# A change to a kernel

A Trainium2 kernel in raw Bass. Each change is traced through the code before it is run; then its result is given, and at the end why.

## The inputs

From the reference program:

~~~python
D_MODEL = 2048
BATCH = 1
SEQ = 256
DEPTH = 1
N_BRANCH = 4
BRANCH_W = 1024
POOL_W = BRANCH_W
POOL_WINDOWS = (2, 4, 8, 16)
POOL_GROUPS = len(POOL_WINDOWS)
POOL_GW = POOL_W // POOL_GROUPS
SGU_W = BRANCH_W
SGU_HEADS = 8
SGU_HD = SGU_W // SGU_HEADS
CHUNK = 128
N_Q_HEADS = 16
N_KV_HEADS = 2
Q_PER_KV = N_Q_HEADS // N_KV_HEADS
HEAD_DIM = 64
ATTN_W = N_Q_HEADS * HEAD_DIM
KV_W = N_KV_HEADS * HEAD_DIM
WINDOW = 128
BLOCK = 128
NUM_BUCKETS = 32
MAX_DISTANCE = 128
CONV_W = BRANCH_W
CONV_K = 31
ALPHA = (2 * DEPTH) ** 0.25
BETA = (8 * DEPTH) ** -0.25
LN_EPS = 1e-5
IN_SPLITS = (POOL_W, POOL_W,
             SGU_W, SGU_W, SGU_W,
             ATTN_W, KV_W, KV_W, ATTN_W,
             2 * CONV_W, CONV_W,
             N_BRANCH * D_MODEL)
D_IN = sum(IN_SPLITS)
SPLIT_POINTS = [int(p) for p in np.cumsum(IN_SPLITS)[:-1]]
GRID_W = 64
CTX_LEN = 256
HEAD_DIM_2 = 128
N_GROUPS = 4
HEADS_PER_GROUP = D_MODEL // (N_GROUPS * HEAD_DIM_2)
Q_BLOCK = 128
def setup_inputs(seed=0):
    out = dict(first_inputs(seed))
    for name, value in second_inputs(seed + 1).items():
        if name != "x":
            out[name + "_2"] = value
    return out
def setup_inputs(seed=0):
    import zlib
    import numpy as np
    out = dict(_drawn_inputs(seed))
    spreads = {}
    factors = {'pool_scale': 6.865,
     'sgu_ln_g': 8.0,
     'sgu_ln_b': 8.0,
     'sgu_b': 5.784,
     'attn_sinks': 8.0,
     'rel_bias': 6.721,
     'conv_b': 8.0,
     'conv_ln_g': 8.0,
     'conv_ln_b': 8.0,
     'g_attn_2': 8.0,
     'g_ffn_2': 4.424,
     'na_rpb_2': 8.0,
     'gqa_gq_2': 8.0,
     'gqa_gk_2': 8.0,
     'mla_gq_2': 8.0,
     'mla_gkv_2': 8.0,
     'diff_lq1_2': 3.697,
     'diff_lk1_2': 3.157,
     'diff_lq2_2': 5.384,
     'diff_lk2_2': 8.0,
     'diff_gsub_2': 8.0,
     'g_final_2': 2.735}
    for name, (base, spread) in spreads.items():
        noise = np.random.default_rng([zlib.crc32(name.encode()), seed]).standard_normal(out[name].shape)
        drawn = base * np.exp(spread * noise) if base else spread * noise
        out[name] = jnp.asarray(drawn.astype(out[name].dtype))
    for name, factor in factors.items():
        out[name] = (out[name] * factor).astype(out[name].dtype)
    return out
~~~

## The kernel

This version passes the check below. Parts that the changes do not touch are left out, as marked.

~~~python
import math
from contextlib import ExitStack
import numpy as np
import concourse.bass as bass
from concourse import mybir
F32 = mybir.dt.float32
F32R = mybir.dt.float32r
ALU = mybir.AluOpType
ACT = mybir.ActivationFunctionType
AX = mybir.AxisListType.X
BASE = 16512
KB = 1024
NRAW = 3
NSPL = 5
LEAD = 4
NMAIN = 4
SLACK = 3.0
NF = [0]
RESUME = 0.4
MAXST = 6
RT = [0.26, 0.25, 0.0, 0.1, 0.2, 0.0, 1.2, 0.0, 0.5]
NEG = -1e30
ALPHA = 2 ** 0.25
EPS_LN = 1e-5
EPS_RMS = 1e-6
LAM0 = 0.8 - 0.6 * math.exp(-0.3 * 0)
class DmaSlot:
    def __init__(self, sem):
        self.sem, self.n = sem, 0
class Queues:
    def __init__(self, sems):
        self.sems = sems
        self.cnt = {e: 0 for e in sems}
        self.q = {e: [] for e in sems}
        self.seen = {e: {} for e in sems}
    def _waits(self, e, waits):
        for w in waits:
            if w is None:
                continue
            if isinstance(w, list):
                self._waits(e, w)
                continue
            sem, v = w
            if self.seen[e].get(id(sem), 0) < v:
                self.seen[e][id(sem)] = v
                self.q[e].append(("wait", sem, v))
    def op(self, e, fn, *waits, sig=None):
        self._waits(e, waits)
        if sig is None:
            sig = e != "P"
        if sig:
            self.cnt[e] += 1
            self.q[e].append(("op", fn, self.sems[e], 1))
            return (self.sems[e], self.cnt[e])
        self.q[e].append(("op", fn, None, 0))
        return None
    def dma(self, e, dst, src, slot, *waits):
        self._waits(e, waits)
        slot.n += 16
        self.q[e].append(("op", lambda g: g.dma_start(dst, src), slot.sem, 16))
        return (slot.sem, slot.n)
    def wait(self, e, *waits):
        self._waits(e, waits)
    def run(self, e, eng):
        for item in self.q[e]:
            if item[0] == "wait":
                eng.wait_ge(item[1], item[2])
            else:
                ins = item[1](eng)
                if item[2] is not None:
                    ins.then_inc(item[2], item[3])
def t5_buckets():
    n = np.arange(128)
    nf = np.maximum(n, 1).astype(np.float32)
    large = 16 + (np.log(nf / np.float32(16)) / np.float32(math.log(8)) * np.float32(16)).astype(np.int32)
    return np.where(n < 16, n, np.minimum(large, 31))
# ... lines 77 to 93 left out
    def rope(dim):
        t = np.arange(256)
        row, col = (t // 64).astype(np.float32), (t % 64).astype(np.float32)
        da = dim // 2
        inv = (1.0 / (np.float32(10000.0) ** (np.arange(0, da, 2, dtype=np.float32) / np.float32(da)))).astype(np.float32)
        ang = np.concatenate([row[:, None] * inv, col[:, None] * inv], -1).astype(np.float32)
        co, si = np.cos(ang), np.sin(ang)
        return np.stack([np.concatenate([co, co], -1), np.concatenate([-si, si], -1)], 1).astype(np.float32)
# ... lines 102 to 104 left out
def program(nc, I, out, stage=0, dbg=None):
    ctx = ExitStack()
    with ctx:
        def sem(name):
            return ctx.enter_context(nc.semaphore(name))
        def at(name, off, shape, dt=F32):
            n = 4
            for s in shape[1:]:
                n *= s
            assert off % 32 == 0
            return nc.alloc_sbuf_tensor_at(name, shape, dt, offset=BASE + off)
# ... lines 116 to 124 left out
        oSG = o; o += 4 * KB
        oSW = o; o += 4 * KB
        oEX = o; o += 4 * KB
        oAC = o; o += 4 * KB
# ... lines 129 to 132 left out
        wlo = at("wlo", oLO, [128, NSPL, 2, 512], F32R)
        sg = at("sg", oSG, [128, 2, 512])
        acc = at("acc", oAC, [128, 2, 512])
        sm = [oSM]
        def small(name, shape, dt=F32):
            n = 4
            for s in shape[1:]:
                n *= s
            r = at(name, sm[0], shape, dt)
            sm[0] += -(-n // 32) * 32
            return r
# ... lines 144 to 164 left out
        banks = [ctx.enter_context(nc.psum_tensor(f"pb{i}", [128, 512], F32)) for i in range(8)]
        sems = {e: sem("e" + e) for e in "PVAGS"}
        Q = Queues(sems)
        rawslot = [DmaSlot(sem(f"dw{i}")) for i in range(NRAW)]
        nslots = [0]
        def slot():
            nslots[0] += 1
            return DmaSlot(sem(f"dm{nslots[0]}"))
        def dram(name, shape):
            return nc.dram_tensor(name, shape, F32, kind="Internal").ap()
# ... lines 175 to 178 left out
        def V(fn, *w, n=64, rate=0.96):
            clock["V"] += 0.07 + n / (1e3 * rate)
            return Q.op("V", fn, *w)
        def A(fn, *w, n=64):
            clock["A"] += 0.19 + n / 1.2e3
            return Q.op("A", fn, *w)
        def G(fn, *w): return Q.op("G", fn, *w)
        def P(fn, *w, sig=False): return Q.op("P", fn, *w, sig=sig)
        def act(dst, src, f, *w, **kw):
            return A(lambda e: e.activation(dst, src, f, **kw), *w, n=dst.free_size())
        def copyA(dst, src, *w):
            return act(dst, src, ACT.Copy, *w)
        def copyV(dst, src, *w):
            return V(lambda e: e.tensor_copy(dst, src), *w, n=dst.free_size())
        def tt(dst, a, b, op, *w):
            return V(lambda e: e.tensor_tensor(dst, a, b, op), *w, n=dst.free_size())
        def ts(dst, a, s1, s2, o1, o2, *w):
            return V(lambda e: e.tensor_scalar(dst, a, s1, s2, o1, o2), *w, n=dst.free_size())
        def ts1(dst, a, s1, o1, *w):
            return V(lambda e: e.tensor_scalar(dst, a, s1, None, o1), *w, n=dst.free_size())
        def stt(dst, a, s, b, o1, o2, *w):
            return V(lambda e: e.scalar_tensor_tensor(dst, a, s, b, o1, o2), *w, n=dst.free_size())
        def mm(dst, l, r, start, stop, *w, sig=False):
            clock["P"] += max(64, dst.free_size()) * (1 if l.dtype == F32R else 4) / 2.4e3
            return P(lambda e: e.matmul(dst, l, r, start=start, stop=stop), *w, sig=sig)
        def tr(dst, src, *w, sig=False):
            n = src.shape[0]
            clock["P"] += 0.054
            return P(lambda e: e.transpose(dst, src, ident[0:n, 0:n]), *w, sig=sig)
        def f32(ap):
            return ap.bitcast(F32)
        sidefree = {b: None for b in range(NMAIN, 8)}
        held = set()
        def take():
            while True:
                for b in sidefree:
                    if b not in held:
                        held.add(b)
                        return b
                yield False
        def take_n(n):
            while len(held) + n > len(sidefree):
                yield False
            bs = [b for b in sidefree if b not in held][:n]
            held.update(bs)
            return bs
        def give(b, tok):
            held.discard(b)
            sidefree[b] = tok
        ready = {}
        def rstd(dst, src, scale, eps, *w):
            n = src.shape[1]
            t = ts(dst, src, scale, eps, ALU.mult, ALU.add, *w)
            return G(lambda e: e.tensor_tensor(dst, dst, mhalf[:, 0:n], ALU.pow), t, ready["half"])
# ... lines 233 to 239 left out
        jobs = []
        def gemm(src, kts, ncols, stat, tbs, evac, need=(), ktneed=None, evneed=()):
            j = dict(kts=kts, ncols=ncols, stat=stat, tbs=tbs, evac=evac, need=need, kind="mm",
                     ktneed=ktneed or {}, evneed=evneed)
            jobs.append(j)
            n = len(kts)
            for a in range(0, n, 4):
                c = min(4, n - a)
                r = kts[a] * 128
                assert list(kts[a:a + c]) == list(range(kts[a], kts[a] + c))
                loads.append((src[r:r + c * 128, :], c, ncols))
                for b in range(0, c, 2):
                    d = min(2, c - b)
                    subs.append((len(loads) - 1, b, d, j, a + b, a + b + d == n, b + d == c))
                ada_rate[1] += ada_rate[0]
                while ada_rate[1] >= 1:
                    ada_rate[1] -= 1
                    ada_some(1)
        adaq = []
        ada_rate = [0.0, 0.0]
        def ada(col0, two, fin, need=()):
            j = dict(kind="ada", two=two, fin=fin, col0=col0, need=need)
            for a in range(0, 16, 4):
                adaq.append((j, a))
        def ada_some(n):
            for _ in range(n):
                if adaq:
                    j, a = adaq.pop(0)
                    col0 = j["col0"]
                    loads.append((I["w_ada_2"][0, a * 128:(a + 4) * 128, col0:col0 + 512], 4, 512))
                    subs.append((len(loads) - 1, 0, 4, j, a, a == 12, True))
        emitted_loads = [0]
        def emit_load():
            l = emitted_loads[0]
            if l >= len(loads):
                return
            src, c, n = loads[l]
            s = l % NRAW
            raw_tok[l] = Q.dma("S", raw[:, s, 0:c, 0:n], src.rearrange("(k p) n -> p k n", p=128),
                               rawslot[s], raw_free[s])
            emitted_loads[0] += 1
# ... lines 281 to 320 left out
        def ada_side():
            while True:
                if not adapend:
                    yield False
                    continue
                j = adapend.pop(0)
                yield True
                yield from j["fin"](j)
        def ada_cols(row):
# ... lines 330 to 349 left out
            return fin
        def gate_rows(dst, row, n, key, war, after=()):
            while any(k not in ready for k in after) or ("mod", row, n) not in ready:
                yield False
            b = yield from take()
            tv = [V(lambda e, q=q: e.tensor_scalar(gcol[:, q, :], ones[:, :], mod[:, row, 4 * n + q:4 * n + q + 1],
                                                   None, ALU.mult), ready[("mod", row, n)], gfree[0], n=128)
                  for q in range(4)]
            yield True
            for q in range(4):
                t = mm(banks[b][:, q * 128:(q + 1) * 128], gcol[:, q, :], ident[:, :], True, True, tv, sidefree[b],
                       sig=q == 3)
            gfree[0] = t
            yield True
            tv = copyA(dst, banks[b][:, :], t, war() if war else None)
            give(b, tv)
            ready[key] = tv
            yield True
        gfree = [None]
# ... lines 369 to 387 left out
        def tick():
            for e in "VA":
                clock[e] = max(clock[e], clock["P"])
            for _ in range(MAXST):
                if max(clock["V"], clock["A"]) > clock["P"] + SLACK or not step(False):
                    break
        def drain_need(keys):
            for k in keys:
                n = 0
                while k not in ready:
                    if not step():
                        n += 1
                        if n > 3:
                            raise RuntimeError(f"nothing can bring {k}")
        def toks_of(keys):
            return [ready[k] for k in keys if not isinstance(ready[k], bool)]
        def pe_sub(i):
# ... lines 405 to 408 left out
            if k0 == 0:
                drain_need(j["need"])
                Q.wait("P", toks_of(j["need"]))
                j["banks"] = {}
                for tb in j["tbs"]:
# ... lines 414 to 421 left out
            for kk in range(d):
                kt = j["kts"][k0 + kk]
                if kt in j["ktneed"]:
                    drain_need((j["ktneed"][kt],))
                    Q.wait("P", ready[j["ktneed"][kt]])
                for x, tb in enumerate(j["tbs"]):
                    hi, lo = j["stat"](kt, tb)
                    dst = banks[j["banks"][tb]][:, 0:n]
                    H, L = whi[:, u, kk, 0:n], wlo[:, u, kk, 0:n]
# ... lines 431 to 476 left out
        sgfree = [None, None]
        def ev_copy(dst, war=(), key=None, engine=None):
            def f(tb, ps, t):
                w = toks_of(war)
                eng = engine or ("A" if tb % 2 == 0 else "V")
                r = (copyA if eng == "A" else copyV)(dst(tb), ps, t, w)
                if key:
                    ready.setdefault(key + "_", []).append(r)
                    if len(ready[key + "_"]) == key_n[key]:
                        ready[key] = ready[key + "_"]
                return r
            return f
        key_n = {}
        def note(key, tok):
            ready.setdefault(key + "_", []).append(tok)
            if len(ready[key + "_"]) == key_n[key]:
                ready[key] = ready[key + "_"]
# ... lines 494 to 540 left out
        NPR = r
# ... lines 542 to 667 left out
        def stx(kt, tb):
            return (xh[:, kt, tb * 128:(tb + 1) * 128], xl[:, kt, tb * 128:(tb + 1) * 128])
        def win(c0, n, evac, need=("xT",)):
            gemm(W1[:, c0:c0 + n], list(range(16)), n, stx, (0, 1), evac, need)
# ... lines 672 to 677 left out
        def load_ex(src, *w):
            ext[0] = Q.dma("G", exb[:, :], src.partition_broadcast(128), sex, ready["ex_free"], *w)
            return ext[0]
# ... lines 681 to 707 left out
        key_n.update(a_in=4, a_gt=4)
# ... lines 709 to 763 left out
        key_n.update(v_n=4, u_n=4, u_g=4)
        def layer_norm(x, n, tok, eps, ga, ba):
            toks = []
            for c in range(n // 512):
                toks.append(V(lambda e, c=c: e.bn_stats(st[:, c, :], x[:, c * 512:(c + 1) * 512]), tok, stfree[0]))
            t = V(lambda e: e.bn_aggr(mv[:, :], st[:, 0:n // 512, :].rearrange("p a b -> p (a b)")), toks)
            t = rstd(rs[:, 0:1], mv[:, 1:2], 1.0, eps, t)
            t = ts(x, x, mv[:, 0:1], rs[:, 0:1], ALU.subtract, ALU.mult, t)
            stfree[0] = t
            return t
# ... lines 774 to 828 left out
        def merge(i, key, extra=()):
            key_n["m" + key] = 8
            ready_g = {}
            def sty(kt, tb):
                return (yh[:, kt, tb * 128:(tb + 1) * 128], yl[:, kt, tb * 128:(tb + 1) * 128])
            for n in range(4):
                def evg(tb, ps, t):
                    a = act(sg[:, tb, :], ps, ACT.Sigmoid, t, sgfree[tb])
                    sgfree[tb] = a
                    ready_g[tb] = a
                    return a
                def evb(tb, ps, t, n=n):
                    d = merged[:, tb, n * 512:(n + 1) * 512]
                    if i == 0:
                        r = tt(d, sg[:, tb, :], ps, ALU.mult, t, ready_g[tb], ready["mg_free"])
                    else:
                        r0 = tt(sg[:, tb, :], sg[:, tb, :], ps, ALU.mult, t, ready_g[tb])
                        r = tt(d, d, sg[:, tb, :], ALU.add, r0, ready.get(("mer", n, tb)))
                    ready[("mer", n, tb)] = r
                    sgfree[tb] = r
                    note("m" + key, [r, t])
                    return r
                win(10496 + 2048 * i + 512 * n, 512, evg)
                gemm(I["w_branch"][0, i, :, n * 512:(n + 1) * 512], list(range(8)), 512, sty, (0, 1), evb,
                     ("y" + key, "mg_free"))
# ... lines 854 to 863 left out
        key_n.update(d_v=4, d_n=4, d_g=4)
# ... lines 865 to 930 left out
        key_n.update(c_kv=2, c_q=4, c_g=4)
        def ev_kv(tb, ps, t):
            k = ps[:, 0:128].rearrange("p (k d) -> p k d", k=2)
            w = ready["yB_src"]
            a = copyA(kd[:, tb, :, 0, :], k, t, w)
            a = copyA(kd[:, tb, :, 1, :], k, t, w)
            a = copyA(vv[:, tb, :], ps[:, 128:256], t, w)
            note("c_kv", a)
            return a
# ... lines 940 to 948 left out
        def side_c():
# ... lines 950 to 952 left out
            for fb in range(0, 10, 2):
# ... lines 954 to 961 left out
                for i in range(2):
                    f = fb + i
                    dst = q_n[:, :, f, :] if f < 8 else kd[:, :, f - 8, :, :].rearrange("p t a b -> p t (a b)")
                    tv = copyA(dst, banks[bs[i]][:, 0:256].rearrange("p (t c) -> p t c", t=2), t)
                    give(bs[i], tv)
                    tt_.append(tv)
# ... lines 968 to 973 left out
        def side_c_heads(u):
# ... lines 975 to 980 left out
            for g in (u, u + 2):
                tl = []
                for hp in range(2):
# ... lines 984 to 993 left out
                    for i in range(2):
# ... lines 995 to 997 left out
                        tl.append(stt(pb[:, hh, 0:128], banks[b][:, 0:128], 0.125, band[:, h, 128:256],
                                      ALU.mult, ALU.add, t, tb_, pfree))
                        tv = stt(pb[:, hh, 128:384], banks[b][:, 128:384], 0.125, band[:, h, :],
                                 ALU.mult, ALU.add, t, tb_, pfree)
                        tl.append(tv)
                        give(b, tv)
# ... lines 1004 to 1018 left out
                yield True
                t6 = tt(sx[:, 2, :], sx[:, 2, :], sx[:, 3, :], ALU.add, te)
                t7 = V(lambda e: e.reciprocal(sx[:, 4, :], sx[:, 2, :]), t6)
                bo = yield from take()
                for hp in range(2):
# ... lines 1024 to 1031 left out
                    for i in range(2):
                        ta.append(copyA(pt[:, i, :], banks[bs[i]][:, 0:384], t, ptfree))
                        give(bs[i], ta[i])
                    yield True
                    for i in range(2):
                        hh = 2 * hp + i
                        kv = (4 * g + hh) // 8
                        vk = slice(kv * 64, kv * 64 + 64)
                        o1 = banks[bo][:, hh * 64:hh * 64 + 64]
                        o2 = banks[bo][:, 256 + hh * 64:256 + hh * 64 + 64]
                        mm(o1, pt[:, i, 0:128], vv[:, 0, vk], True, True, ta[i], sidefree[bo], ready["c_kv"])
                        mm(o2, pt[:, i, 128:256], vv[:, 0, vk], True, False)
                        t = mm(o2, pt[:, i, 256:384], vv[:, 1, vk], False, True, sig=True)
                    ptfree = t
                yield True
                for bq in range(2):
                    ob = banks[bo][:, 256 * bq:256 * bq + 256].rearrange("p (h d) -> p h d", h=4)
                    ri = sx[:, 4, 4 * bq:4 * bq + 4].unsqueeze(2).broadcast_to([128, 4, 64])
                    od = pb[:, bq, 0:256].rearrange("p (h d) -> p h d", h=4)
                    tv = tt(od, ob, ri, ALU.mult, t, t7)
                    cg = c_g[:, bq, 256 * g:256 * g + 256]
                    r = tt(cg, cg, pb[:, bq, 0:256], ALU.mult, tv, ready["c_g"])
                    note("c_o", r)
                give(bo, tv)
                pfree = r
                yield True
        def side_c_end():
            while "c_o" not in ready:
                yield False
            yield from to_yT(lambda tb: c_g[:, tb, :], "yC", ready["c_o"], "mD")
        key_n["c_o"] = 8
        pbs = [pb1, at("pb2", oS1, [128, 4, 384])]
        pts = [pt1, at("pt2", oSW, [128, 2, 384])]
        sides.append(side_c())
        sides.append(side_c_heads(0))
        sides.append(side_c_heads(1))
        sides.append(side_c_end())
        ada_rate[0] = RT[3]
        merge(3, "D")
        ada_rate[0] = RT[4]
        merge(2, "C")
        while adaq[0][0]["two"]:
            NF[0] += 1
            ada_some(1)
        print('flushed', NF, 'left', len(adaq))
        ada_rate[0] = RT[5]
        mh = at("mh", oFX, [128, 16, 256], F32R)
        ml = at("ml", oFX + 16 * KB, [128, 16, 256], F32R)
        x1 = at("x1", oR2, [128, 2, 2048])
        lnr = [at("lnr0", oS1, [128, 2048]), at("lnr1", oSW, [128, 2048])]
        def side_m():
            while "mC" not in ready:
                yield False
            toks = []
            w = ready["mC"]
            for kp in range(8):
                b = yield from take()
                for k in range(2):
                    for tb in range(2):
                        kt = 2 * kp + k
                        t = tr(banks[b][:, (2 * k + tb) * 128:(2 * k + tb + 1) * 128],
                               merged[:, tb, kt * 128:(kt + 1) * 128], w, sidefree[b], sig=(k == 1 and tb == 1))
                h = mh[:, 2 * kp:2 * kp + 2, :].rearrange("p a b -> p (a b)")
                l = ml[:, 2 * kp:2 * kp + 2, :].rearrange("p a b -> p (a b)")
                ta = copyA(h, banks[b][:, :], t)
                tv = tt(l, banks[b][:, :], f32(h), ALU.subtract, ta)
                toks += [ta, tv]
                give(b, tv)
            ready["mT"] = toks
            ready["merged_free"] = t
            yield True
        def side_x():
            while "yC_src" not in ready:
                yield False
            s = slot()
            ready["x_again"] = Q.dma("G", x1[:, :, :], xv, s, ready["yC_src"])
            yield True
        sides.append(side_x())
        sides.append(side_m())
        def stm(kt, tb):
            return (mh[:, kt, tb * 128:(tb + 1) * 128], ml[:, kt, tb * 128:(tb + 1) * 128])
        key_n["z"] = 8
        for n in range(4):
            def evz(tb, ps, t, n=n):
                d = x1[:, tb, n * 512:(n + 1) * 512]
                r = stt(d, d, ALPHA, ps, ALU.mult, ALU.add, t, ready["x_again"])
                r2 = V(lambda e: e.bn_stats(stz[:, tb, n, :], d), r, n=512)
                note("z", [r, r2, t])
                return r
            gemm(I["w_out"][0, :, n * 512:(n + 1) * 512], list(range(16)), 512, stm, (0, 1), evz, ("mT", "x_again"))
        mod_keys = [("mod", 0, n) for n in range(4)] + [("mod", 1, n) for n in range(4)]
        def to_hT(src, tok, Ac, Bc, hi, lo, tbs, war):
            toks = []
            nb = len(tbs)
            for kp in range(8):
                b = yield from take()
# ... lines 1128 to 1134 left out
                for k in range(2):
                    kt = 2 * kp + k
                    tv = ts(sg[:, g, k * w:(k + 1) * w], banks[b][:, k * w:(k + 1) * w], Ac[:, kt:kt + 1],
                            Bc[:, kt:kt + 1], ALU.mult, ALU.add, t, sgfree[g])
                give(b, tv)
                s = sg[:, g, 0:2 * w].rearrange("p (k c) -> p k c", k=2)
                h = hi[:, 2 * kp:2 * kp + 2, tbs[0] * 128:tbs[0] * 128 + w]
                l = lo[:, 2 * kp:2 * kp + 2, tbs[0] * 128:tbs[0] * 128 + w]
                ta = copyA(h, s, tv, war)
                tl = tt(l, s, f32(h), ALU.subtract, ta, tv, war)
                sgfree[g] = tl
                toks += [ta, tl]
                yield True
# ... lines 1148 to 1154 left out
        def side_hc():
            while "yC_src" not in ready or "merged_free" not in ready or "mC" not in ready \
                    or any(k not in ready for k in mod_keys):
                yield False
            tm = [ready[k] for k in mod_keys]
            ga = par[:, col["ga"]:col["ga"] + 16]
            a1 = stt(acx[:, 0, :], mod[:, 1, :], 1.0, ga, ALU.add, ALU.mult, tm, ready["ex_free"])
            a2 = stt(acx[:, 1, :], mod[:, 3, :], 1.0, ga, ALU.add, ALU.mult, tm, ready["ex_free"])
            ready["acx"] = [a1, a2]
            s = slot()
# ... lines 1165 to 1180 left out
        def side_ln1():
            while "yC_src" not in ready:
                yield False
            ready["lnr"] = [Q.dma("G", lnr[i][:, :], I[n][0].partition_broadcast(128), slot(), ready["yC_src"],
                                  ready["ex_free"]) for i, n in enumerate(("ln_g", "ln_b"))]
            yield True
        def side_x1():
# ... lines 1188 to 1198 left out
            for tb in range(2):
                x = x1[:, tb, :]
                t = stt(x, x, mvz[:, tb, 0:1], lnr[0][:, :], ALU.subtract, ALU.mult, ta, ready["lnr"], ready["z"])
                t = stt(x, x, rs[:, 2 + tb:3 + tb], lnr[1][:, :], ALU.mult, ALU.add, t)
                tl.append(t)
            td = Q.dma("S", scr_x1, x1[:, :, :], slot(), tl)
# ... lines 1205 to 1232 left out
        def st2(kt, tb):
            if tb < 2:
                return (hxh[:, kt, tb * 128:(tb + 1) * 128], hxl[:, kt, tb * 128:(tb + 1) * 128])
            return (hch[:, kt, (tb - 2) * 128:(tb - 1) * 128], hcl[:, kt, (tb - 2) * 128:(tb - 1) * 128])
        def win2(c0, n, tbs, evac, need=("hx", "hc")):
            gemm(W2[:, c0:c0 + n], list(range(16)), n, st2, tbs, evac, need)
        XT, ALL = (0, 1), (0, 1, 2, 3)
# ... lines 1240 to 1244 left out
        streams = [dict(pp=pp, pT=at("pT", oSG, [128, 4, 256]), sx=sm5[:, 0, :], pf=None, tf=None),
                   dict(pp=at("ppb", oS1, [128, 2, 512]), pT=at("pTb", oS1 + 4 * KB, [128, 4, 256]), sx=sm5[:, 1, :],
                        pf=None, tf=None)]
        oh = at("oh", oFX, [128, 16, 256], F32R)
        ol = at("ol", oFX + 16 * KB, [128, 16, 256], F32R)
        M0, M1 = oR1, oR2
# ... lines 1251 to 1268 left out
        def flat(ap):
            return ap.rearrange("p a b -> p (a b)")
        def cp(view, key, n, war):
            key_n[key] = n
            return ev_copy(view, war, key)
        CT = (2, 3)
# ... lines 1275 to 1289 left out
        def stq(kt, tb):
            return (cqh[:, kt, tb * 128:(tb + 1) * 128], cql[:, kt, tb * 128:(tb + 1) * 128])
        def stk(kt, tb):
            return (ckh[:, kt, tb * 128:(tb + 1) * 128], ckl[:, kt, tb * 128:(tb + 1) * 128])
# ... lines 1294 to 1331 left out
        def head_norm(x, g, grow_, tok, w):
            tmp = rt[:, 0:g * 128].rearrange("p (g d) -> p g d", g=g)
            a = tt(tmp, x, x, ALU.mult, tok, rtfree[0])
            c = V(lambda e: e.tensor_reduce(rs[:, w:w + g], tmp, AX, ALU.add), a)
            t = rstd(rs[:, w:w + g], rs[:, w:w + g], 1.0 / 128, EPS_RMS, c)
            r = None
            for h in range(g):
                r = stt(x[:, h, :], x[:, h, :], rs[:, w + h:w + h + 1], grow_, ALU.mult, ALU.mult, t, ready["grow"])
            rtfree[0] = r
            return r
        def softmax(S, bs, t, scale, bias=None):
# ... lines 1343 to 1364 left out
        def pT_copy(S, x, b, t):
            ta = copyA(S["pT"][:, :, x * 128:(x + 1) * 128], banks[b][:, :].rearrange("p (c q) -> p c q", c=4), t,
                       S["tf"], sgfree, ready["x1_done"])
            give(b, ta)
            return ta
        def pT_trans(b, src, tok):
            for c in range(4):
                t = tr(banks[b][:, c * 128:(c + 1) * 128], src[:, c * 128:(c + 1) * 128], tok, sidefree[b], sig=c == 3)
            return t
        def attend(S, pairs, scale, vcols, dest, w, bias=None):
# ... lines 1375 to 1398 left out
        def dest_ot(h):
            def f(ps, t):
                r = copyA(ot[:, h, :], ps, t)
                ready[("ot", h)] = r
                return r
            return f
        def dest_oT(h):
            def f(ps, t):
                a = copyA(oh[:, h, :], ps, t, ready["df_v"])
                r = tt(ol[:, h, :], ps, f32(oh[:, h, :]), ALU.subtract, a, t, ready["df_v"])
                ready[("oT", h)] = [a, r]
                return r
            return f
# ... lines 1412 to 1431 left out
            def load_bias(h):
                n = h % 2
                toks = []
                for r in range(4):
                    src = bass.AP(tensor=snav, offset=(h * 15 + 7 - r) * 128 + 63,
                                  ap=[[P60 - 1, 64], [128, 4], [1, 64]])
                    toks.append(Q.dma("G", nb_[n][(r % 2) * 64:(r % 2) * 64 + 64, r // 2, :, :], src, nbs[n][r],
                                      ready["scr_na"], nbfree[n]))
                v = nb_[n][:, :, :, :].rearrange("p a b c -> p (a b) c")
                return tt(v, v, nam[:, :].unsqueeze(1).broadcast_to([128, 8, 64]), ALU.add, toks, ready["nam"])
# ... lines 1442 to 1459 left out
        def side_gq():
            while any(k not in ready for k in ("gq_q", "gq_kv", "x1_done", "rope", "grow")):
                yield False
            tq = []
            for tb in XT:
                t = head_norm(gq_q[:, tb, :, :], 4, grow[:, 0, :], ready["gq_q"], 0)
                tq.append(rope(gq_q[:, tb, :, :], ropeA[:, tb, :, :], 128, t))
                yield True
            tk = []
            for tb in ALL:
# ... lines 1470 to 1473 left out
                yield True
            tq = yield from in_place([([gq_q[:, tb, h, :] for tb in XT], gq_q[:, :, h, :]) for h in range(4)], tq)
            tk = yield from in_place([([gq_kv[:, tb, h, :] for tb in ALL], gq_kv[:, :, h, :]) for h in range(2)], tk)
            for h in range(4):
                yield from attend(streams[1], lambda x: [(gq_q[:, x, h, :], gq_kv[:, :, h // 2, :])], 128 ** -0.5,
                                  lambda c: gq_kv[:, c, 2 + h // 2, :], dest_ot(4 + h),
                                  [tq, tk, ready["gq_kv"]])
            ready["o_gq"] = [ready[("ot", 4 + h)] for h in range(4)]
            yield True
        def side_ml1():
            while any(k not in ready for k in ("ml_q", "ml_c", "o_na", "rope")):
                yield False
            tq = []
            for tb in XT:
                a = act(rt[:, :], ml_q[:, tb, :], ACT.Square, ready["ml_q"], rtfree[0], accum_out=rs[:, 8 + tb:9 + tb])
                rtfree[0] = a
# ... lines 1490 to 1503 left out
            for kp in range(2):
                b = yield from take()
                for k in range(2):
                    for tb in XT:
                        kt = 2 * kp + k
                        t = tr(banks[b][:, (2 * k + tb) * 128:(2 * k + tb + 1) * 128], ml_q[:, tb, kt * 128:(kt + 1) * 128],
                               tq, sidefree[b], sig=(k == 1 and tb == 1))
                yield True
                def gk(k):
                    kt = 2 * kp + k
                    return kt, par[:, col["mq"] + kt:col["mq"] + kt + 1], banks[b][:, k * 256:(k + 1) * 256]
# ... lines 1515 to 1533 left out
            for kt in range(2):
# ... lines 1535 to 1539 left out
                give(bs[kt], r)
            a = copyA(kpT[:, :], banks[bs[2]][0:64, :], t)
            give(bs[2], a)
            toks.append(a)
            ready["ml_T"] = toks
            yield True
        def side_df():
            while any(k not in ready for k in ("df_q", "df_k", "o_gq", "rope", "lam", "ml_T")):
                yield False
            tq, tk = [], []
            for tb in XT:
                tq.append(rope(df_q[:, tb, :, :].rearrange("p h (i d) -> p (h i) d", i=2), ropeB[:, tb, :, :], 64,
                               ready["df_q"]))
# ... lines 1553 to 1555 left out
                yield True
            tq = yield from in_place([([df_q[:, tb, h, :] for tb in XT], df_q[:, :, h, :]) for h in range(4)], tq)
            tk = yield from in_place([([df_k[:, tb, h, :] for tb in ALL], df_k[:, :, h, :]) for h in range(4)],
                                     [tk, ready["df_k"]])
            while "df_v" not in ready:
                yield False
            S = streams[1]
            pp, sx = S["pp"], S["sx"]
            for h in range(4):
                bo = yield from take()
                for x in range(2):
# ... lines 1567 to 1571 left out
                    yield True
                    tr_ = yield from softmax(S, bs, t, 0.125)
                    t1 = tt(sx[:, 8:9], sx[:, 7:8], lamt[:, 0:1], ALU.mult, tr_, ready["lam"])
                    t2 = ts1(pp[:, 0, :], pp[:, 0, :], sx[:, 6:7], ALU.mult, tr_)
                    t3 = stt(pp[:, 0, :], pp[:, 1, :], sx[:, 8:9], pp[:, 0, :], ALU.mult, ALU.add, t1, t2)
                    b = yield from take()
                    yield True
                    tl = pT_trans(b, pp[:, 0, :], t3)
                    S["pf"] = [tl, t3]
                    yield True
                    ta = pT_copy(S, x, b, tl)
                    yield True
                    for c in range(4):
                        t = mm(banks[bo][:, x * 128:(x + 1) * 128], S["pT"][:, c, x * 128:(x + 1) * 128],
                               df_v[:, c, h * 128:(h + 1) * 128], c == 0, c == 3, ta, ready["df_v"], sidefree[bo],
                               sig=c == 3)
                    S["tf"] = t
                yield True
                tn_ = []
                a = copyA(pp[:, 0, 0:256], banks[bo][:, 0:256], t, S["pf"])
                give(bo, a)
                for x in range(2):
                    o_ = pp[:, 0, x * 128:(x + 1) * 128]
                    s = act(pp[:, 1, x * 128:x * 128 + 128], o_, ACT.Square, a, S["pf"], accum_out=rs[:, 14 + x:15 + x])
                    s = rstd(rs[:, 14 + x:15 + x], rs[:, 14 + x:15 + x], 1.0 / 128, EPS_RMS, s)
                    tn_.append(stt(o_, o_, rs[:, 14 + x:15 + x], grow[:, 2, :], ALU.mult, ALU.mult, s, ready["grow"]))
                yield True
                b = yield from take()
                for x in range(2):
                    t = tr(banks[b][:, x * 128:(x + 1) * 128], pp[:, 0, x * 128:(x + 1) * 128], tn_, sidefree[b], sig=x == 1)
                S["pf"] = [t, s]
                yield True
                give(b, dest_oT(12 + h)(banks[b][:, 0:256], t))
                yield True
            ready["o_df"] = True
        def side_ml2():
            while any(k not in ready for k in ("mkv0", "mkv1", "mq0", "mq1", "o_df")):
                yield False
            mw = [ready[k] for k in ("mkv0", "mkv1", "mq0", "mq1")]
            tr_ = []
            q4 = mq[:, :, :].rearrange("p t (h e) -> p t h e", h=4)
            k4 = mkv[:, :, :].rearrange("p t (h e) -> p t h e", h=4)
            for tb in XT:
                tr_.append(rope(q4[:, tb, :, 128:192], ropeB[:, tb, :, :], 64, mw))
                yield True
            t1 = yield from in_place([([q4[:, tb, h, 0:128] for tb in XT], q4[:, :, h, 0:128]) for h in range(4)], mw)
            t2 = yield from in_place([([q4[:, tb, h, 128:192] for tb in XT],
                                       mqp[:, h, :].rearrange("p (t c) -> p t c", t=2)) for h in range(4)], tr_)
            t3 = yield from in_place([([k4[:, tb, h, 0:128] for tb in ALL], k4[:, :, h, 0:128]) for h in range(4)], mw)
            for h in range(4):
                yield from attend(streams[0], lambda x: [(q4[:, x, h, 0:128], k4[:, :, h, 0:128]),
                                             (mqp[:, h, x * 128:(x + 1) * 128], kpT[:, :])], 192 ** -0.5,
                                  lambda c: k4[:, c, h, 128:256], dest_oT(8 + h),
                                  [t1, t2, t3, ready["ml_T"], mw])
            ready["mla_free"] = [ready[("oT", 8 + h)] for h in range(4)]
            yield True
        def side_ot():
            while "o_gq" not in ready or "df_v" not in ready:
                yield False
            for h in range(8):
                a = copyA(oh[:, h, :], ot[:, h, :], ready[("ot", h)], ready["df_v"])
                r = tt(ol[:, h, :], ot[:, h, :], f32(oh[:, h, :]), ALU.subtract, a, ready[("ot", h)], ready["df_v"])
                ready[("oT", h)] = [a, r]
                if h % 2:
                    yield True
        sides.append(side_tables())
        sides.append(side_na())
        sides.append(side_gq())
        sides.append(side_ml1())
        sides.append(side_ot())
        sides.append(side_df())
        sides.append(side_ml2())
        x2 = at("x2", oMG, [128, 2, 2048])
        gta = at("gta", M0, [128, 2, 512])
        gtfree = [None, None]
        def side_x2():
            while "mla_free" not in ready:
                yield False
            ready["x2"] = Q.dma("G", x2[:, :, :], scr_x1, slot(), ready["scr_x1"], ready["mla_free"])
            yield True
        sides.append(side_x2())
        def sto(kt, tb):
            return (oh[:, kt, tb * 128:(tb + 1) * 128], ol[:, kt, tb * 128:(tb + 1) * 128])
        key_n["x2o"] = 8
        def out2(n):
            def ev(tb, ps, t):
                d = x2[:, tb, n * 512:(n + 1) * 512]
                r0 = tt(sg[:, tb, :], gta[:, n % 2, :], ps, ALU.mult, t, ready[("gta", n)], streams[0]["tf"], sgfree[tb])
                r = tt(d, d, sg[:, tb, :], ALU.add, r0, ready["x2"])
                sgfree[tb] = r
                gtfree[n % 2] = r0
                if tb == 1:
                    ready[("o2", n)] = r0
                note("x2o", [r, t])
                return r0
            return ev
        order = list(range(8)) + [12, 13, 14, 15, 8, 9, 10, 11]
        gcol = at("gcol", oEX, [128, 4, 128])
        def side_gta():
            while "mla_free" not in ready:
                yield False
            gfree[0] = [ready[("oT", h)] for h in range(8)]
            for n in range(4):
                while n >= 2 and ("o2", n - 2) not in ready:
                    yield False
                yield from gate_rows(gta[:, n % 2, :], 6, n, ("gta", n), lambda n=n: [gtfree[n % 2], ready["mla_free"]])
        sides.append(side_gta())
        for n in range(4):
            gemm(I["w_out_2"][0][:, n * 512:(n + 1) * 512], order, 512, sto, XT, out2(n),
                 (), ktneed={kt: ("oT", kt) for kt in range(16)},
                 evneed=("x2", ("gta", n)))
        fh, fl = (at("fh", oFX, [128, 16, 256], F32R), at("fl", oFX + 16 * KB, [128, 16, 256], F32R))
        sil = at("sil", oFY, [128, 2, 512])
        hn = at("hn", oFY + 4 * KB, [128, 2, 512])
        gtf = at("gtf", oFY + 8 * KB, [128, 4, 512])
        idh = at("idh", oR1, [128, 24, 256], F32R)
        idl = at("idl", oR1 + 24 * KB, [128, 24, 256], F32R)
        acf = acx[:, 0, :]
        def side_h2():
            while "x2o" not in ready or any(("mod", 5, n) not in ready or ("mod", 4, n) not in ready for n in range(4)):
                yield False
            tm = [ready[("mod", c, n)] for c in (4, 5) for n in range(4)]
            a0 = stt(acf, mod[:, 5, :], 1.0, par[:, col["gf"]:col["gf"] + 16], ALU.add, ALU.mult, tm,
                     [ready[("oT", h)] for h in range(8)])
            toks = []
            free = None
            xn_ = [at("xq0", oFY, [128, 2048]), at("xq1", oFY + 8 * KB, [128, 2048])]
            tn_ = []
            for tb in XT:
                t = act(xn_[tb][:, :], x2[:, tb, :], ACT.Square, ready["x2o"], ready["mla_free"], accum_out=rs[:, 16 + tb:17 + tb])
                t = rstd(rs[:, 18 + tb:19 + tb], rs[:, 16 + tb:17 + tb], 1.0 / 2048, EPS_RMS, t)
                tn_.append(ts1(xn_[tb][:, :], x2[:, tb, :], rs[:, 18 + tb:19 + tb], ALU.mult, t))
            tk, t = yield from to_hT(lambda tb: xn_[tb][:, :], tn_, acf, mod[:, 4, :], fh, fl, (0, 1),
                                     [ready["x2o"], a0])
            ready["h2"] = tk
            ready["fy_free"] = [t, tk]
            yield True
        sides.append(side_h2())
        def stf(kt, tb):
            return (fh[:, kt, tb * 128:(tb + 1) * 128], fl[:, kt, tb * 128:(tb + 1) * 128])
        def sti(kt, tb):
            return (idh[:, kt % 24, tb * 128:(tb + 1) * 128], idl[:, kt % 24, tb * 128:(tb + 1) * 128])
        silfree = [None, None]
        hnfree = [None]
        gtok = {}
        def ev_gate(s):
            def f(tb, ps, t):
                a = act(sil[:, tb, :], ps, ACT.Sigmoid, t, silfree[tb], ready["fy_free"])
                r = tt(sil[:, tb, :], sil[:, tb, :], ps, ALU.mult, a)
                gtok[s, tb] = r
                return r
            return f
        def ev_up(s):
            key_n[f"hn{s}"] = 2
            def f(tb, ps, t):
                r = tt(hn[:, tb, :], sil[:, tb, :], ps, ALU.mult, t, gtok[s, tb], hnfree[0], ready["fy_free"])
                silfree[tb] = r
                note(f"hn{s}", r)
                return r
            return f
        def side_id():
            for s in range(11):
                while f"hn{s}" not in ready:
                    yield False
                while s >= 6 and "dn0" not in ready:
                    yield False
                w = ready["dn0"] if s >= 6 else [ready["x2o"], ready["mla_free"], ready["h2"]]
                toks = []
                for cp_ in range(2):
                    b = yield from take()
                    for c in range(2):
                        for tb in XT:
                            k = 2 * cp_ + c
                            t = tr(banks[b][:, (2 * c + tb) * 128:(2 * c + tb + 1) * 128],
# ... lines 1746 to 1750 left out
                    l = idl[:, kt:kt + 2, :].rearrange("p a b -> p (a b)")
                    ta = copyA(h, banks[b][:, :], t, w)
                    tv = tt(l, banks[b][:, :], f32(h), ALU.subtract, ta, w)
                    give(b, tv)
# ... lines 1755 to 1758 left out
        def side_gtf():
            while "h2" not in ready:
                yield False
            for n in range(4):
                yield from gate_rows(gtf[:, n, :], 7, n, ("gtf", n), lambda: ready["fy_free"])
        sides.append(side_id())
        sides.append(side_gtf())
        ada_rate[0] = RT[8]
        def down(half, n):
            key_n[f"dn{half}"] = 8
            def f(tb, ps, t):
                d = x2[:, tb, n * 512:(n + 1) * 512]
                r0 = tt(sil[:, tb, :], gtf[:, n, :], ps, ALU.mult, t, ready[("gtf", n)], silfree[tb], gtok[10 if half else 5, tb])
                r = tt(d, d, sil[:, tb, :], ALU.add, r0)
                silfree[tb] = r
                note(f"dn{half}", [r, t])
                return r0
            return f
        for half, ss in ((0, range(6)), (1, range(6, 11))):
            for s in ss:
                gemm(I["ffn_wg_2"][0][:, 512 * s:512 * s + 512], list(range(16)), 512, stf, XT, ev_gate(s), ("h2",))
                gemm(I["ffn_wu_2"][0][:, 512 * s:512 * s + 512], list(range(16)), 512, stf, XT, ev_up(s), ())
            k0 = 4 * ss[0]
            kts = list(range(k0, k0 + 4 * len(ss)))
            for n in range(4):
                gemm(I["ffn_wd_2"][0][:, n * 512:(n + 1) * 512], kts, 512, sti, XT, down(half, n), (),
                     ktneed={kt: f"id{kt // 4}" for kt in kts}, evneed=(("gtf", n),))
        assert not adaq
        main()
        drain_need(("dn1",))
# ... lines 1789 to 1792 left out
        outv = out[0].rearrange("(b p) d -> p b d", p=128)
        for tb in XT:
            t = act(gfx[:, tb, :], x2[:, tb, :], ACT.Square, ready["dn1"], accum_out=rs[:, 20 + tb:21 + tb])
            t = rstd(rs[:, 22 + tb:23 + tb], rs[:, 20 + tb:21 + tb], 1.0 / 2048, EPS_RMS, t)
            for c in range(2):
                cs = slice(c * 1024, (c + 1) * 1024)
                t2 = stt(gfx[:, tb, cs], x2[:, tb, cs], rs[:, 22 + tb:23 + tb], gfin[:, cs], ALU.mult, ALU.mult, t, tg)
                last.append(Q.dma("S", outv[:, tb, cs], gfx[:, tb, cs], slot(), t2))
        fin(nc, ctx, Q, last)
# ... lines 1802 to 1805 left out
    def _(eng):
        Q.run("S", eng)
    @block.gpsimd
    def _(eng):
        Q.run("G", eng)
    @block.scalar
    def _(eng):
        Q.run("A", eng)
    @block.vector
    def _(eng):
        Q.run("V", eng)
    @block.tensor
    def _(eng):
        Q.run("P", eng)
_INS = ["x", "w_in", "pool_w", "pool_scale", "sgu_ln_g", "sgu_ln_b", "sgu_w", "sgu_b", "attn_sinks", "rel_bias",
        "conv_w", "conv_b", "conv_ln_g", "conv_ln_b", "w_branch", "w_out", "ln_g", "ln_b", "c_2", "ctx_2", "c_ctx_2",
        "w_ada_2", "b_ada_2", "g_attn_2", "g_ffn_2", "w_in_2", "w_out_2", "na_rpb_2", "gqa_gq_2", "gqa_gk_2",
        "mla_gq_2", "mla_gkv_2", "mla_wuq_2", "mla_wukv_2", "diff_lq1_2", "diff_lk1_2", "diff_lq2_2", "diff_lk2_2",
        "diff_gsub_2", "ffn_wg_2", "ffn_wu_2", "ffn_wd_2", "g_final_2"]
def kernel(**inputs):
# ... lines 1826 to 1833 left out
    for name, a in given.items():
        arrays[f"in_{name}"] = a
        aps[name] = nc.dram_tensor(f"in_{name}", a.shape, _mybir.dt.from_np(a.dtype), kind="ExternalInput").ap()
    out = nc.dram_tensor("out_0", (1, 256, 2048), _mybir.dt.float32, kind="ExternalOutput").ap()
# ... lines 1838 to 1841 left out
~~~

## The check

Each version is built for the chip and then run in the instruction-level simulator with its race detector on. The run must end, and the outputs must be finite and agree with the reference within bounds. A version can fail by a data race, a semaphore race, a deadlock, NaN or inf, wrong values, a read of memory that it has not written, or a refusal by the build. The simulator fills memory that was never written with NaN and refuses most reads of bytes that still belong to an earlier tile. The race detector takes semaphore waits and drains, with what follows from them, as order. Queue order serves between TensorE's matmuls and transposes, except in the row-tile case below; on another engine it does not order a compute instruction's write after an earlier compute instruction's read, whatever the distance. It also counts as data races, when nothing orders them, two engines on one PSUM bank and 32-partition quadrant, reads included; two matmuls from different row tiles of one tiling mode into one bank and quadrant; and two Pool instructions in which different Q7 cores both read or both write the same 16 partitions, the cores being counted from each operand's start partition. A wait on an engine's compute instruction covers its earlier compute instructions. Most reads of SBUF or PSUM bytes last written under another tensor's name are refused, padding included.

## Change 1, to the kernel above

~~~diff
--- before.py
+++ after.py
@@ -12,13 +12,12 @@
 KB = 1024
 NRAW = 3
 NSPL = 5
-LEAD = 4
+LEAD = 3
 NMAIN = 4
 SLACK = 3.0
-NF = [0]
 RESUME = 0.4
 MAXST = 6
-RT = [0.26, 0.25, 0.0, 0.1, 0.2, 0.0, 1.2, 0.0, 0.5]
+RT = [0.4, 0.3, 0.0, 0.2, 0.5, 0.0, 0.7, 0.7, 0.5]
 NEG = -1e30
 ALPHA = 2 ** 0.25
 EPS_LN = 1e-5
@@ -1071,9 +1070,7 @@
         ada_rate[0] = RT[4]
         merge(2, "C")
         while adaq[0][0]["two"]:
-            NF[0] += 1
             ada_some(1)
-        print('flushed', NF, 'left', len(adaq))
         ada_rate[0] = RT[5]
         mh = at("mh", oFX, [128, 16, 256], F32R)
         ml = at("ml", oFX + 16 * KB, [128, 16, 256], F32R)
@@ -1605,7 +1602,7 @@
                 yield True
             ready["o_df"] = True
         def side_ml2():
-            while any(k not in ready for k in ("mkv0", "mkv1", "mq0", "mq1", "o_df")):
+            while any(k not in ready for k in ("mkv0", "mkv1", "mq0", "mq1")):
                 yield False
             mw = [ready[k] for k in ("mkv0", "mkv1", "mq0", "mq1")]
             tr_ = []
@@ -1642,7 +1639,8 @@
         sides.append(side_df())
         sides.append(side_ml2())
         x2 = at("x2", oMG, [128, 2, 2048])
-        gta = at("gta", M0, [128, 2, 512])
+        gta = at("gta", oSW, [128, 2, 512])
+        x2p = at("x2p", M0, [128, 2, 2048])
         gtfree = [None, None]
         def side_x2():
             while "mla_free" not in ready:
@@ -1656,7 +1654,9 @@
         def out2(n):
             def ev(tb, ps, t):
                 d = x2[:, tb, n * 512:(n + 1) * 512]
-                r0 = tt(sg[:, tb, :], gta[:, n % 2, :], ps, ALU.mult, t, ready[("gta", n)], streams[0]["tf"], sgfree[tb])
+                p = x2p[:, tb, n * 512:(n + 1) * 512]
+                r0 = tt(sg[:, tb, :], p, ps, ALU.add, t, ready[("x2p", n, tb)], streams[0]["tf"], sgfree[tb])
+                r = tt(sg[:, tb, :], gta[:, n % 2, :], sg[:, tb, :], ALU.mult, ready[("gta", n)], r0)
                 r = tt(d, d, sg[:, tb, :], ALU.add, r0, ready["x2"])
                 sgfree[tb] = r
                 gtfree[n % 2] = r0
@@ -1665,20 +1665,30 @@
                 note("x2o", [r, t])
                 return r0
             return ev
-        order = list(range(8)) + [12, 13, 14, 15, 8, 9, 10, 11]
+        def part2(n):
+            def ev(tb, ps, t):
+                w = toks_of(("mkv0", "mkv1", "mq0", "mq1"))
+                r = copyA(x2p[:, tb, n * 512:(n + 1) * 512], ps, t, w)
+                ready[("x2p", n, tb)] = r
+                return r
+            return ev
+        first, second = list(range(8)), [12, 13, 14, 15, 8, 9, 10, 11]
         gcol = at("gcol", oEX, [128, 4, 128])
         def side_gta():
-            while "mla_free" not in ready:
-                yield False
-            gfree[0] = [ready[("oT", h)] for h in range(8)]
+            while ("oT", 7) not in ready:
+                yield False
+            gfree0 = gfree[0] = [ready[("oT", h)] for h in range(8)]
             for n in range(4):
                 while n >= 2 and ("o2", n - 2) not in ready:
                     yield False
-                yield from gate_rows(gta[:, n % 2, :], 6, n, ("gta", n), lambda n=n: [gtfree[n % 2], ready["mla_free"]])
+                yield from gate_rows(gta[:, n % 2, :], 6, n, ("gta", n), lambda n=n: [gtfree[n % 2], gfree0])
         sides.append(side_gta())
         for n in range(4):
-            gemm(I["w_out_2"][0][:, n * 512:(n + 1) * 512], order, 512, sto, XT, out2(n),
-                 (), ktneed={kt: ("oT", kt) for kt in range(16)},
+            gemm(I["w_out_2"][0][:, n * 512:(n + 1) * 512], first, 512, sto, XT, part2(n),
+                 ("mkv0", "mkv1", "mq0", "mq1"), ktneed={kt: ("oT", kt) for kt in first})
+        for n in range(4):
+            gemm(I["w_out_2"][0][:, n * 512:(n + 1) * 512], second, 512, sto, XT, out2(n),
+                 (), ktneed={kt: ("oT", kt) for kt in second},
                  evneed=("x2", ("gta", n)))
         fh, fl = (at("fh", oFX, [128, 16, 256], F32R), at("fl", oFX + 16 * KB, [128, 16, 256], F32R))
         sil = at("sil", oFY, [128, 2, 512])
~~~

### Trace

1. The diff in order.
   - Constants: `LEAD` 4 to 3, new `RT` rates, and `NF` with its increment and print removed.
   - `side_ml2`: its guard loses `"o_df"`.
   - `gta` moves from `M0` to `oSW` ([128, 2, 512], 4 KiB). New `x2p` at `M0`, [128, 2, 2048], 16 KiB.
   - `out2`: one multiply becomes an add of `x2p` and PSUM, a multiply by `gta`, and then the old add into `x2`.
   - `part2`: new evacuation, a ScalarE copy of a PSUM bank into `x2p`.
   - `order` splits into `first` (kt 0..7) and `second` (12..15, 8..11).
   - `side_gta`: waits for `("oT", 7)` instead of `"mla_free"`, and its WAR list uses `gfree0`.
   - The four `w_out_2` gemms become eight.

2. Constants. Printed uses of `NF` are its definition, the increment and the print; all three go. `LEAD` is used only in lines left out. `RT` alters how many ada jobs are interleaved. `while adaq[0][0]["two"]` and `assert not adaq` depend on totals from unprinted `ada` calls, so neither can be decided from the page. Nothing printed shows a fault.

3. Arithmetic of the split. Previously the result was x2 + gta * (sum over 16 kt). Now `part2` stores the sum over kt 0..7, and `out2` forms p + ps, times gta, added to d. Eight plus eight kt cover 0..15 once. `gemm` asserts contiguous groups of four: [0..3], [4..7], [12..15], [8..11] all hold. Loads are `src[r:r+512]` with r = 0, 512, 1536, 1024. The intended value is right.

4. Names and first writes. `x2p` is [128, 2, 2048]; `part2(n)` for n = 0..3 and tb = 0, 1 writes all eight [128, 512] pieces under that name. All four `first` gemms are queued before any `second` gemm, so `ready[("x2p", n, tb)]` should exist when `out2` runs. The evacuation call sits in unprinted `pe_sub` lines, but the job order is as printed. The token is a ScalarE count, and the add on V waits for it. The first read is covered.

5. Operand legality. `tt(sg, p, ps, ADD)` has one SBUF and one PSUM input, so only one PSUM tensor. The multiply has two SBUF inputs, both starting at partition 0. The ScalarE copy PSUM to SBUF is fp32. All are legal.

6. Is the PSUM bank released correctly? Only the first instruction of `out2` reads `ps`, and the function returns `r0`, that instruction's token. The bank release on `r0` is therefore sufficient.

7. Does the final add in `out2` wait for the multiply it reads? The lines are:
   `r0 = tt(sg[:, tb, :], p, ps, ALU.add, ...)`
   `r = tt(sg[:, tb, :], gta[:, n % 2, :], sg[:, tb, :], ALU.mult, ready[("gta", n)], r0)`
   `r = tt(d, d, sg[:, tb, :], ALU.add, r0, ready["x2"])`
   Let the V count be k after the first. `r0` is (V semaphore, k). The multiply waits for V >= k and its token is k+1. The last add names `r0`, that is V >= k, and `ready["x2"]`, a DMA semaphore. Its own token is k+2. The multiply's token k+1 is bound to `r` and overwritten without ever being passed.

8. Does some emitted wait close that gap? `_waits` emits only where `seen[e] < v`. On the multiply, `seen["V"]` for V's semaphore reached at least k, so the last add emits nothing for `r0`. `ready["x2"]` is one DMA token, and once seen it emits nothing either; even when emitted it orders nothing about the multiply. Run with n = 0, tb = 0: add k writes `sg[:, 0, :]`, multiply k+1 rewrites it, add k+2 reads the same 2 KiB per partition with no wait reaching k+1. For n = 1, tb = 1 in the middle, and n = 3, tb = 1 at the end, the same three lines give the same offsets. No instruction lies between the multiply and the add, since `tt` calls `Q.op("V", ...)` consecutively.

9. Does VectorE's own queue make that safe? The Trainium skill's VectorE page ("The DRAIN you can't avoid") states that the per-op pipeline flush does not make a same-engine read after write safe, and that a `tensor_copy` reading the tail of a tile just written saw stale columns without a semaphore. The detector takes only semaphore waits and explicit drains as order here, and `Q.run` emits no drain. The old pair carried `r0` precisely as this wait, and it covered the only writer of `sg` then. With a second writer added, it no longer does. This is an unordered write and read of `sg` in every one of the eight calls.

10. Does the reuse of `gta` share the gap? `gtfree[n % 2] = r0` now names the add, which does not read `gta`; the multiply at k+1 does. For n = 2, `gate_rows` does `copyA(dst, ..., war())` with `gtfree[0]` = k of n = 0, tb = 1. ScalarE may write `gta[:, 0, :]` with nothing guaranteed to cover the multiply. `("o2", n)` is also set to `r0`, but only gates emission. This is a second possible race, between V's read and A's write.

11. Reuse of `sg`: `sgfree[tb] = r` is k+2. A wait on an engine's compute instruction covers its earlier compute instructions, so the next writer of `sg` is ordered after both. That place is clean.

12. Placement of `x2p` and `gta`. `x2p` covers 16 KiB of `oR1`, after tokens of mkv0, mkv1, mq0, mq1. Tenants of `M0`, and whether `streams[0]["pp"]` or `rt` lies at `oSW`, are in lines left out, so this is undecided.

13. Removed wait on `o_df`. It formerly made `mla_free` imply that differential attention was done. `side_x2` now loads `x2` at `oMG` after MLA only. Where `df_q`, `df_k` and `df_v` live is not printed; undecided. The guards still lead forward: `("oT", 7)` comes from `side_ot`, which needs only `o_gq` and `df_v`, so no printed cycle appears.

14. Weighing. The multiply to add pair on `sg` in `out2` is unordered on every schedule and is met at the first `out2` evacuation. The `gta` reuse is a further, schedule-dependent one. Space, ada totals and aliasing rest on unseen lines and show no certain earlier failure. The forecast is a data race reported on `sg`.

Verdict before the run: it fails with a data race (chance of passing: 3 in 100).

### Result

The version failed with a data race.

~~~text
RaceCondition: Single-core race (core 0)
READ(sg_52) without proper synchronization with prior op WRITE(sg_52) which is DVE instruction #1950, but this READ is only synchronized with DVE instructions through #1949.
Prior Instruction I-9046 : DVE TensorTensor wait:S[eV]>=1949 out=[dt.float32@sg_52_set:[[1024, 128], [1, 512]]] in=[dt.float32@gta_152_set:[[1024, 128], [1, 512]], dt.float32@sg_52_set:[[1024, 128], [1, 512]]] op=AluOpType.mult  update:S[eV]++1
Current Instruction I-9048 : DVE TensorTensor wait:S[dm48]>=16 out=[dt.float32@x2_151_set:[[4096, 128], [1, 512]]] in=[dt.float32@x2_151_set:[[4096, 128], [1, 512]], dt.float32@sg_52_set:[[1024, 128], [1, 512]]] op=AluOpType.add  update:S[eV]++1
~~~

## Trying a fix

Step 7 found this. The prior multiply I-9046 is DVE #1950; the current READ, the add I-9048, is covered only through #1949, the `x2p` add's `r0`. It needs the multiply's token. `gtfree`, named in step 10, needs that token too; `r0` still correctly releases the bank.

~~~diff
--- before.py
+++ after.py
@@ -1657,8 +1657,8 @@
                 p = x2p[:, tb, n * 512:(n + 1) * 512]
                 r0 = tt(sg[:, tb, :], p, ps, ALU.add, t, ready[("x2p", n, tb)], streams[0]["tf"], sgfree[tb])
-                r = tt(sg[:, tb, :], gta[:, n % 2, :], sg[:, tb, :], ALU.mult, ready[("gta", n)], r0)
-                r = tt(d, d, sg[:, tb, :], ALU.add, r0, ready["x2"])
+                r1 = tt(sg[:, tb, :], gta[:, n % 2, :], sg[:, tb, :], ALU.mult, ready[("gta", n)], r0)
+                r = tt(d, d, sg[:, tb, :], ALU.add, r1, ready["x2"])
                 sgfree[tb] = r
-                gtfree[n % 2] = r0
+                gtfree[n % 2] = r1
                 if tb == 1:
                     ready[("o2", n)] = r0
~~~

The final add now waits for the multiply, and ScalarE's rewrite of `gta` waits for its last reader. The new wait names an instruction already earlier in the VectorE queue, so it adds no cycle, and no space changes. The remaining risk is a hidden fault: `gta` at `oSW`, `x2p` at `M0`, or `x2` loaded while differential attention still runs. Those placements rest on left-out lines, but the waits chosen look deliberate, so passing is more likely than not. Chance of passing: 70 in 100.

The patched version passed the check.

The run confirms that the race on `sg` is gone and that no other fault shows in the simulator; the patched version was not run on a chip. Passing `r1` to the last add cures the fault and gives up no part of the change. The `gtfree` hunk was not tested alone. The text before the patch says that `gtfree` "needs that token too"; it does not, since the `gcol` operations behind `("o2", n - 2)` already cover the multiply.

## Why change 1 failed

On VectorE, a read after a write in the same queue needs a wait that reaches the last writer, directly or through other waits, or a drain between them. The Trainium skill's VectorE page says that the per-op DRAIN does not make such a read safe, and reports stale tail columns on trn2 with no semaphore between consecutive operations. Before the change, `r0` was the token of the only new writer of `sg`, so the same add was safe. A chip could read stale `sg` too; these exact shapes were not run there.

The trace in hindsight. The forecast of the trace was right. Steps 7 and 8 decided it, and step 9 gave the rule. Step 10 is false where it says "with nothing guaranteed to cover the multiply", and so is step 14 where it counts the `gta` reuse as a further race. For n >= 2, `side_gta` holds `gate_rows` back until `("o2", n - 2)` is set, after all three V operations are queued. Its four `gcol` operations on V therefore follow the multiply, the matmuls wait for them as `tv`, and `copyA` waits for the matmul token `t`, which covers the multiply. Steps 2, 12 and 13 left the ada totals, the aliases at `oSW` and `M0`, and the removed `o_df` wait open on unprinted lines; the patched version settles these for the simulator only.

To carry over. When an in-place operation is inserted between a producer and its consumer in raw Bass, check that a wait of the consumer, or a drain before it, reaches the new last writer, even on the same VectorE queue. Before calling a stale token a race, follow the other waits for transitive cover.
